# A change to a kernel

A Trainium2 kernel in raw Bass. Each change is traced through the code before it is run; then its result is given, and at the end why.

## The inputs

From the reference program:

~~~python
D_MODEL = 2048
BATCH = 1
SEQ = 256
DEPTH = 1
HEAD_DIM = 128
BRANCH_W = D_MODEL // 2
N_BRANCH = 3
NSA_HEADS = BRANCH_W // HEAD_DIM
NSA_KV_HEADS = NSA_HEADS // 4
NSA_GROUP = NSA_HEADS // NSA_KV_HEADS
CMP_BLOCK = 32
CMP_STRIDE = 16
SEL_BLOCK = 64
SEL_TOPK = 16
WINDOW = 512
Q_BLOCK = 128
SEL_QCHUNK = 16
SB_HEADS = BRANCH_W // HEAD_DIM
HG_DK = 128
HG_DV = 128
HG_HEADS = BRANCH_W // HG_DV
HG_CHUNK = 64
D_FF = 256 * ((8 * D_MODEL // 3 + 255) // 256)
CONV_W = 3
REL_BUCKETS = 32
REL_MAX_DIST = 128
EPS = 1e-6
NEG = -1e30
TINY = 1e-30
NSA_Q = NSA_HEADS * HEAD_DIM
NSA_KV = NSA_KV_HEADS * HEAD_DIM
NSA_GATE = 3 * NSA_HEADS
SB_W = SB_HEADS * HEAD_DIM
HG_KW = HG_HEADS * HG_DK
HG_VW = HG_HEADS * HG_DV
SPLIT_SIZES = (NSA_Q,) + (NSA_KV,) * 6 + (NSA_GATE,) + (SB_W,) * 3 + (HG_KW, HG_KW, HG_VW, HG_VW, N_BRANCH * D_MODEL)
IN_COLS = sum(SPLIT_SIZES)
N_HEADS = 4
BRANCH_WIDTH = N_HEADS * HEAD_DIM
N_BRANCHES = 4
DIFF_DIM = HEAD_DIM // 2
IDX_HEADS = 16
def setup_inputs(seed=0):
    out = dict(first_inputs(seed))
    for name, value in second_inputs(seed + 1).items():
        if name != "x":
            out[name + "_2"] = value
    return out
def setup_inputs(seed=0):
    import zlib
    import numpy as np
    out = dict(_drawn_inputs(seed))
    spreads = {}
    factors = {'norm_attn': 3.96,
     'nsa_q_gain': 8.0,
     'nsa_k_gain': 8.0,
     'cmp_pos': 8.0,
     'rel_bias': 7.347,
     'hg_norm_gain': 8.0,
     'norm_ffn': 4.158,
     'conv_b': 4.206,
     'diff_lq1_2': 64.0,
     'diff_lk1_2': 6.183,
     'diff_lq2_2': 42.048,
     'diff_lk2_2': 31.096,
     'diff_subln_w_2': 42.788,
     'norm_w_2': 3.713,
     'fox_b_f_2': 8.0}
    for name, (base, spread) in spreads.items():
        noise = np.random.default_rng([zlib.crc32(name.encode()), seed]).standard_normal(out[name].shape)
        drawn = base * np.exp(spread * noise) if base else spread * noise
        out[name] = jnp.asarray(drawn.astype(out[name].dtype))
    for name, factor in factors.items():
        out[name] = (out[name] * factor).astype(out[name].dtype)
    return out
~~~

## The kernel

This version passes the check below. Parts that the changes do not touch are left out, as marked.

~~~python
from contextlib import ExitStack
import math
import concourse.bass as bass
import numpy as np
from concourse import mybir
F32 = mybir.dt.float32
F32R = mybir.dt.float32r
I32 = mybir.dt.int32
ALU = mybir.AluOpType
ACT = mybir.ActivationFunctionType
AX = mybir.AxisListType.X
T = 256
P = 128
D = 2048
KT = D // P
HEADS = 8
KV = 2
HEADS2 = 4
# ... lines 19 to 21 left out
CMP_L = 32
IDX_HEADS = 16
TOPK = T // 4
EPS = 1e-6
# ... lines 26 to 42 left out
N_SB1 = 8
N_HG = 32
N_CW = 4
WOVEN = (0, 1, 0, 0, 1, 0)
# ... lines 47 to 71 left out
def use(n):
    if n < B_WOVEN + len(WOVEN):
        return n - WOVEN[:max(0, n - B_WOVEN)].count(0)
# ... lines 75 to 77 left out
def stream_index(n):
    if isinstance(n, int) and B_WOVEN <= n < B_WOVEN + len(WOVEN):
        k = n - B_WOVEN
        return (B_WOVEN, B_SB2)[sum(WOVEN[:k])] if WOVEN[k] else B_CW + WOVEN[:k].count(0)
    return n
C_ONES, C_EPS = 0, P
C_ID = C_EPS + 1
C_NEGGE, C_NEG1, C_LE, C_SBM = (C_ID + i * P for i in range(1, 5))
C_HGM = C_SBM + SEG
C_GT = C_HGM + 7 * P
C_ROW = C_GT + P
N_CONST = C_ROW + 1
V_ATTN, V_FFN, V_N2, V_FIN = 0, 16, 32, 48
V_QG, V_KG, V_HG, V_SUB = 64, 65, 68, 69
V_CONV = 70
V_POS = V_CONV + 4 * 2 * FT
V_W2 = V_POS + 2 * CMP_L
V_BF = V_W2 + 2 * P
V_LAM = V_BF + HEADS2
N_VEC = V_LAM + 4
# ... lines 98 to 102 left out
def build(nc, wstream, xT_d, const_d, vec_d, tab_d, hot_d, out):
# ... lines 104 to 108 left out
    with ExitStack() as ctx:
        base = (nc.sbuf_base + 63) // 64 * 64
        TILE = T * 4
# ... lines 112 to 115 left out
        o_ar = o_hl + KT * TILE
        o_small = o_ar + 92 * TILE
        top = [o_small]
        def at(name, shape, offset, dt=F32):
            return nc.alloc_sbuf_tensor_at(name, shape, dt, offset=offset)
        def small(name, cols, dt=F32):
            t = at(name, [P, cols], top[0], dt)
            top[0] += (cols * 4 + 31) // 32 * 32
            return t
# ... lines 125 to 129 left out
        XR = at("XR", [P, KT, T], o_hh)
        A = at("arena", [P, 92, T], o_ar)
        SCR = at("scratch", [P, KT * T], o_ar + 76 * TILE)
        XT = at("XT", [P, KT, T], o_ar + 76 * TILE)
        GL = at("GL", [P, KT * T], o_hl)
        XT1 = A[:, 8:24, :]
        XT2 = A[:, 0:16, :]
# ... lines 137 to 143 stand in the diff
        ACTH, ACTL = ACTX[:, 0, :, :], ACTX[:, 1, :, :]
        cbuf = at("cbuf", [P, 2, 2, T], o_ar + 88 * TILE)
        YH = at("YH", [P, 16, T], o_ar + 40 * TILE, F32R)
        YL = at("YL", [P, 16, T], o_ar + 58 * TILE, F32R)
        XG = [XT, A[:, 72:88, :], GL[:, :].rearrange("p (k t) -> p k t", t=T), XT2]
        U_STEP = (16, 32, 36)
        UX = [at(f"UX{i}", [P, KT + d, T], o_ar + a * TILE, F32R) for i, (a, d) in enumerate(zip((40, 24, 8), U_STEP))]
        UH = [u[:, 0:KT, :] for u in UX]
        UL = [u[:, d:d + KT, :] for u, d in zip(UX, U_STEP)]
        NM = [XG[0], XG[1], A[:, 60:76, :], A[:, 40:56, :]]
# ... lines 154 to 159 stand in the diff
        gates = small("gates", T)
        gate6 = small("gate6", HEADS * 6)
        gtmp = small("gtmp", 64)
        sc = small("sc", 32)
        st = small("st", 32)
        kc = small("kc", 32)
        vc = small("vc", T)
        gl = small("gl", 64 * 5)
        fsig = [gates, vc]
        tm = small("tm", 2 * 32)
        lsf = small("lsf", 5 * 8)
        sel = small("sel", 24)
        top8 = small("top8", 16)
        lam = small("lam", 16)
        gring = [[SCR[:, 3072 + i * T:3072 + (i + 1) * T] for i in range(4)],
                 [A[:, 56, :], A[:, 57, :], gates[:, :], vc[:, :]]]
        assert top[0] <= nc.sbuf_usable_end, (top[0], nc.sbuf_usable_end)
        sqsum, sqt = gates, vc
        def C(c, n=P):
            return cst[:, c:c + n]
        ones, ident = C(C_ONES), C(C_ID)
        gps = [ctx.enter_context(nc.psum_tensor(f"gemm{i}", [P, 512], F32)) for i in range(2)]
        M = ctx.enter_context(nc.psum_tensor("mix", [P, 6, 512], F32))
        OUT_AT = (0, 1, 2, 4, 8, 12, KT)
        def token_half(h):
            return slice(h * P, h * P + P)
# ... lines 186 to 194 left out
        def halves(bank):
            return bank.rearrange("p (c t) -> p t c", c=2)
        names = """gains_in ones_in const_in tab_in bias_rows bias_evac row_out bias_out
 sq_ready sq_sum acc_ready xg_ready xg_h xg_l f_taps hp_ready rstd_ready ss_ready ln_ready fin_out hh_ready h_ready
 fin_sq warm_zero hi_ready lo_ready hi_piece lo_piece x_high x_low gemm_done evac_done
 act_step dve_step g0_sig
 nsa_qk blk_f blk_h blk_l gelu_act gelu_dve
# ... lines 202 to 208 stand in the diff
 z_sig v2_t v2_done fox_mm tm_c fs_ln fs_ls fs_lb fs_bias
# ... lines 210 to 216 stand in the diff
        gate_in = [ctx.enter_context(nc.semaphore(f"gate_in{i}")) for i in range(3)]
        piece_in = [[ctx.enter_context(nc.semaphore(f"piece_in{n}{q}")) for q in range(3)] for n in range(3)]
# ... lines 219 to 221 left out
        class Step:
            def __init__(self, eng, sem):
                self.eng, self.sem, self.n, self.it, self.per = eng, sem, 0, 0, 0
            def mark(self, ins):
                ins.then_inc(self.sem, 1)
                self.n += 1
                return ins
            def hold(self):
                self.eng.wait_ge(self.sem, self.n + self.it * self.per)
# ... lines 231 to 271 left out
        def tiles(a, b):
            return A[:, a:b, :].rearrange("p a t -> p (a t)")
# ... lines 274 to 310 left out
        def _(sp):
            def load(n, slot):
                sp.dma_start(raw[slot][:, :], pick(wstream, stream_index(n))).then_inc(raw_in[slot], 16)
            def reload(n, slot, turn, i, j):
                sp.wait_ge(s["gemm_done"], n + 1)
                load(n + RING, slot)
            def spill(layer, first, u0):
                def body(n, slot, turn, i, j):
                    reload(n, slot, turn, i, j)
                    sp.wait_ge(s["evac_done"], i + (u0 + 1))
                    sp.dma_start(pick(gate_d, i + first), gring[layer][j % 4]).then_inc(gate_out[j % 4], 16)
                return body
            def load_x(a, b, sem):
                sp.dma_start(XT[:, a:b, :], xT_d[:, a:b, :]).then_inc(sem, 16)
            def load_piece(n, k):
                sp.dma_start(raw[n][:, fourth(k)], wstream[n][:, fourth(k)]).then_inc(piece_sem(n, k), 16)
            load_x(0, 2, x_in[0])
            sp.dma_start(vec[:, 0:V_QG], vec_d[:, 0:V_QG]).then_inc(s["gains_in"], 16)
# ... lines 329 to 335 left out
            load_piece(2, 2)
            load_piece(2, 3)
            sp.dma_start(raw[3][:, 0:1024], wstream[3][:, 0:1024]).then_inc(half_in, 16)
            sp.dma_start(raw[3][:, 1024:2048], wstream[3][:, 1024:2048]).then_inc(raw_in[3], 16)
            sp.dma_start(cst[:, 0:C_ID], const_d[:, 0:C_ID]).then_inc(s["ones_in"], 16)
            blocks(sp, 0, RING, reload)
            sp.dma_start(vec[:, V_QG:], vec_d[:, V_QG:]).then_inc(s["const_in"], 16)
            sp.dma_start(cst[:, C_ID:], const_d[:, C_ID:]).then_inc(s["const_in"], 16)
            blocks(sp, RING, B_WOVEN - 2 * RING, reload)
            for n in range(B_WOVEN - RING, B_WOVEN + len(WOVEN) + 1):
                reload(n, n % RING, n // RING, 0, 0)
            blocks(sp, B_WOVEN + len(WOVEN) + 1, B_G - B_WOVEN - len(WOVEN) - 1, reload)
            blocks(sp, B_G, 2 * N_G, spill(0, 0, use(B_G)))
            blocks(sp, B_G0, B_G2 - B_G0, reload)
            blocks(sp, B_G2, 4 * N_G, spill(1, 2 * N_G, use(B_G2)))
            blocks(sp, B_Y2, N_BLOCKS - RING - B_Y2, reload)
            for k, (a, b) in enumerate(zip(OUT_AT, OUT_AT[1:])):
                sp.wait_ge(s["fin_out"], k + 1)
                sp.dma_start(out[P * a:P * b, :].rearrange("(k p) t -> p k t", p=P), NM[3][:, a:b, :]
                             ).then_inc(s["out_done"], 16)
            sp.wait_ge(s["out_done"], (len(OUT_AT) - 1) * 16)
# ... lines 357 to 439 left out
        def _(pe):
# ... lines 441 to 456 left out
            def project(n0, count, mh, ml, fresh=None):
                u0 = use(n0)
                def body(n, slot, turn, i, j):
                    pe.wait_ge(s["lo_ready"], n + 1)
                    u, bank = u0 + i, (u0 + j) % 2
# ... lines 462 to 502 left out
            def advance(count, fresh=None):
                project(at[0], count, hk, xk, fresh=fresh)
                at[0] += count
            def norm_sums(r):
                bank = sums[r]
                if r != 0:
                    pe.wait_ge(s["acc_ready"], r)
                    ins = pe.matmul(bank, ones, sqsum[:, :], start=True, stop=r != 2)
                if r in (0, 2):
                    pe.wait_ge(s["ones_in"], 16)
                    pe.wait_ge(s["sq_sum"], 5 if r == 0 else 8)
                    ins = pe.matmul(bank, ones, SQ[r][:, 0, :], start=r == 0, stop=True)
                ins.then_inc(s["ss_ready"], 1)
            def early(r, n0, began, count):
                for j in range(began, began + count):
# ... lines 518 to 523 left out
                    if j > (7 if r == 0 else 5):
                        pe.wait_ge(s["evac_done"], use(n0) + j - (7 if r == 0 else 5))
# ... lines 526 to 531 stand in the diff
            for i in range(N_WARM):
                pe.matmul(M[:, 5, 0:T], A[:, 20, 0:P], A[:, 20, :], start=True, stop=True)
            def piece(n, q):
                pe.wait_ge(*piece_done("lo", n, q))
# ... lines 536 to 546 left out
            for k in range(KT):
                if k % 8 == 0:
                    pe.wait_ge(*half_done("lo", k // 8))
# ... lines 550 to 563 left out
                ins = pe.matmul(gps[u % 2][0:56, :].rearrange("p (c t) -> p c t", c=2), whi[n % RING][:, k * P:k * P + 56], xk(k),
                                start=k == 0, stop=k == KT - 1)
# ... lines 566 to 578 stand in the diff
                j = b // 2
                for i in range(BT):
                    l = (b % 2) * BT + i
                    h = M[0:64, 0, j * P:(j + 1) * P]
                    pe.matmul(h, blkX[:, j, l, :], whi[n % RING][:, cols(i)], start=l == 0, stop=False)
                    ins = pe.matmul(h, blkX[:, j, l, :], wlo[n % RING][:, cols(i)], start=False, stop=l == CMP_L - 1)
# ... lines 585 to 612 left out
            pe.wait_ge(s["head_sq"], 2)
            pe.matmul(M[:, 0, 0:30], ones, gl[:, 0:30], start=True, stop=True).then_inc(s["head_ss"], 1)
# ... lines 615 to 618 left out
            pe.wait_ge(s["nsa_qk"], 1)
# ... lines 620 to 693 left out
            ins.then_inc(s["hgv_t"], 1)
            advance(1)
            for lv in range(8):
# ... lines 697 to 707 stand in the diff
                if lv:
                    pe.wait_ge(s["hg_a"], lv)
                for h in range(HEADS):
                    w = slice(h * P, h * P + P)
                    ins = pe.matmul(M[:, (4 if lv == 7 else 0) + h // 4, (h % 4) * P:(h % 4) * P + P], KS[:, w], QS[:, w],
                                    start=True, stop=True)
                ins.then_inc(s["hg_c"] if lv == 7 else s["hg_s"], 1)
            advance(1)
            pe.wait_ge(s["hg_a"], 8)
            pe.wait_ge(s["hg_cc"], 1)
            cross = tiles(16, 20)
            for h in range(HEADS):
                o, w = M[:, h // 2, (h % 2) * T:(h % 2) * T + T], slice(h * P, h * P + P)
                pe.matmul(o[:, 0:P], A[:, 60 + h, 0:P], AA0[:, w], start=True, stop=True)
                pe.matmul(o[:, P:T], A[:, 60 + h, 0:P], cross[:, w], start=True, stop=False)
                ins = pe.matmul(o[:, P:T], A[:, 60 + h, P:T], AA1[:, w], start=False, stop=True)
            ins.then_inc(s["hg_o"], 1)
# ... lines 725 to 731 stand in the diff
                pe.wait_ge(s["o_l"], n + 1)
                branch(B_Y + n * N_Y, OX[n % 2])
# ... lines 734 to 803 left out
            pe.matmul(M[:, 5, 0:2], ones, lam[:, 0:2], start=True, stop=True).then_inc(s["fox_mm"], 1)
# ... lines 805 to 846 left out
            for i in range(4 * HEADS2):
# ... lines 848 to 857 left out
                advance(1)
# ... lines 859 to 865 stand in the diff
                    pe.wait_ge(s["att_out"], HEADS + i)
# ... lines 867 to 900 left out
        def _(act):
            me = Step(act, s["act_step"])
            f = act.activation
            def split(n, slot, turn):
                act.wait_ge(raw_in[slot], (turn + 1) * 16)
                f(whi[slot][:, :], raw[slot][:, :], ACT.Copy).then_inc(s["hi_ready"], 1)
# ... lines 907 to 929 left out
            def advance(count):
                while count:
                    first, end, take = [x for x in stages if x[0] <= at[0] < x[1]][0]
                    n = min(count, end - at[0])
                    plain(at[0], n, take(at[0] - first))
                    at[0] += n
                    count -= n
            def root(r):
                act.preload_act_table_set("sqrt_and_others")
                act.wait_ge(s["ss_ready"], r + 1)
                f(rstd[:, :], sums[r], ACT.Sqrt, bias=cst[:, C_EPS:C_EPS + 1], scale=1.0 / D).then_inc(s["ln_ready"], 1)
            def high(r, k):
                act.wait_ge(s["hp_ready"], 4 * r + k + 1)
                c = slice(4 * k, 4 * k + 4)
                f(HH[:, c, :], NM[r][:, c, :], ACT.Copy).then_inc(s["hh_ready"], 1)
            def early_high(r, count, c):
                act.wait_ge(s["xg_ready"], count)
                f(UH[r][:, c, :], XG[r][:, c, :], ACT.Copy).then_inc(s["xg_h"], 1)
# ... lines 948 to 959 left out
            def high_piece(n, q):
                act.wait_ge(piece_sem(n, q), 16)
                f(whi[n][:, fourth(q)], raw[n][:, fourth(q)], ACT.Copy).then_inc(piece_done("hi", n, q)[0], 1)
# ... lines 963 to 979 left out
            for h in range(2):
                act.wait_ge(raw_in[3] if h else half_in, 16)
                c = slice(1024 * h, 1024 * h + 1024)
                f(whi[3][:, c], raw[3][:, c], ACT.Copy).then_inc(half_done("hi", h)[0], 1)
            def square(k):
                f(SQ[0][:, 4 * k:4 * k + 4, :], XT[:, 4 * k:4 * k + 4, :], ACT.Square).then_inc(s["sq_ready"], 1)
            square(0)
            square(1)
            split(4, 0, 1)
            square(2)
            square(3)
            act.wait_ge(s["ones_in"], 16)
            split(5, 1, 1)
            act.wait_ge(s["bias_rows"], 1)
            f(brow[0:N_BROW, :], M[0:N_BROW, 0, :], ACT.Copy).then_inc(s["bias_evac"], 1)
            split(6, 2, 1)
            root(0)
            early(0, 0)
            at[0] = EARLY[0]
# ... lines 999 to 1017 stand in the diff
            f(tiles(18, 20), M[:, 3, :], ACT.Copy).then_inc(s["vt_done"], 1)
# ... lines 1019 to 1024 left out
            f(gl[:, 256:316], M[:, 5, 0:60], ACT.Copy).then_inc(s["gelu_act"], 1)
# ... lines 1026 to 1029 left out
            f(gl[:, 0:30], kc[:, 0:30], ACT.Square).then_inc(s["head_sq"], 1)
            advance(1)
            act.wait_ge(s["head_ss"], 2)
            me.link(f(gl[:, 64:94], M[:, 0, 0:30], ACT.Ln, bias=cst[:, C_EPS:C_EPS + 1], scale=1.0 / P))
            f(gl[:, 64:94], gl[:, 64:94], ACT.Exp, scale=-0.5).then_inc(s["head_rstd"], 1)
# ... lines 1035 to 1044 left out
            for h in range(HEADS):
# ... lines 1046 to 1049 left out
                f(PC.rearrange("p (t q) -> p t q", t=2), M[0:N_CMP, 4:6, SEG:512], ACT.Copy).then_inc(s["att_ptc"], 1)
# ... lines 1051 to 1054 left out
                f(A[:, h, :], M[:, 3, 0:T], ACT.Copy).then_inc(s["att_out"], 1)
            act.wait_ge(s["row_out"], 16)
            act.wait_ge(s["sbv_t"], 1)
            f(tiles(36, 44), M[:, 0:4, :].rearrange("p a b -> p (a b)"), ACT.Copy).then_inc(s["sbv_done"], 1)
# ... lines 1059 to 1069 left out
            for h in range(HEADS):
# ... lines 1071 to 1077 left out
                f(A[:, 20 + h, :], M[:, b + 1, 0:T], ACT.Copy).then_inc(s["sb_out"], 1)
# ... lines 1079 to 1086 left out
            ins.then_inc(s["hg_k"], 1)
            advance(1)
            me.hold()
            f(SCR[:, 0:2048], SCR[:, 0:2048], ACT.Ln, bias=1.0).then_inc(s["hg_ln"], 1)
            act.wait_ge(s["hgv_t"], 1)
            f(tiles(60, 68), M[:, 0:4, :].rearrange("p a b -> p (a b)"), ACT.Copy).then_inc(s["hgv_done"], 1)
            advance(2)
            def decays(lv):
                m = 1 << lv
                act.wait_ge(s["hg_x0"], lv + 1)
                if lv == 7:
                    f(QS, HF[:, HALF:2 * HALF], ACT.Exp)
                else:
# ... lines 1100 to 1105 stand in the diff
                decays(lv)
                advance(HG_STEP - 1)
            act.wait_ge(s["hg_c"], 1)
            f(tiles(16, 20), M[:, 4:6, :].rearrange("p a b -> p (a b)"), ACT.Copy).then_inc(s["hg_cc"], 1)
# ... lines 1110 to 1112 left out
            for t in range(2):
                o = M[:, 0:4, :].rearrange("p a b -> p (a b)").rearrange("p (h t) -> p h t", t=T)
                ins = f(heads_of(tiles(44, 52), t), o[:, :, t * P:t * P + P], ACT.Copy)
# ... lines 1116 to 1122 stand in the diff
                      bias=cst[:, C_EPS:C_EPS + 1], scale=1.0 / P))
            advance(1)
            me.hold()
            f(tiles(36, 44), tiles(36, 44), ACT.Exp, scale=-0.5).then_inc(s["head_rstd"], 1)
            def operand(n):
# ... lines 1128 to 1132 left out
                f(OH[n % 2][:, :, :], A[:, o:o + 8, :], ACT.Copy).then_inc(s["o_h"], 1)
# ... lines 1134 to 1137 left out
            def merged_high(sem, done, mg, i, w):
                act.wait_ge(sem, done)
                f(HH[:, w * i:w * i + w, :], A[:, mg + w * i:mg + w * i + w, :], ACT.Copy).then_inc(s["mg_h"], 1)
# ... lines 1141 to 1174 left out
            def xg_high(n, bank, i, j, it):
                act.wait_ge(s["xg_ready"], i + 1)
                f(pick_tile(UH[1], i), pick_tile(XG[1], i), ACT.Copy).then_inc(s["xg_h"], 1)
# ... lines 1178 to 1195 left out
            def hi(pair, b):
                act.wait_ge(s["f_act"], pair + 1)
                dst = ACTH[:, pair, :] if isinstance(pair, int) else ACTH[:, bass.ds(pair, 1), :].rearrange("p o t -> p (o t)")
                f(dst, cbuf[:, b, 0, :], ACT.Copy).then_inc(s["f_hi"], 1)
# ... lines 1200 to 1226 left out
            f(SQ[2][:, 0:4, :], XR[:, 8:12, :], ACT.Square).then_inc(s["sq_ready"], 1)
            early_high(2, KT + 4, slice(12, 16))
            f(SQ[2][:, 4:8, :], XR[:, 12:16, :], ACT.Square).then_inc(s["sq_ready"], 1)
# ... lines 1230 to 1233 left out
            for r in range(2):
                act.wait_ge(s["v2_t"], r + 1)
                for i in range(2):
                    v = (8, 20, 32, 44)[2 * r + i]
                    f(tiles(v, v + 4), M[:, 2 * i:2 * i + 2, :].rearrange("p a b -> p (a b)"), ACT.Copy).then_inc(s["v2_done"], 1)
# ... lines 1239 to 1243 left out
            f(tmv[:, :, 16:20], M[:, 4, 0:64].rearrange("p (t c) -> p t c", t=2)[:, :, 16:20], ACT.Copy).then_inc(s["tm_c"], 1)
# ... lines 1245 to 1260 left out
            def y_high(b):
                act.wait_ge(s["y_f"], Y_ORDER.index(b) + 1)
                f(YH[:, 4 * b:4 * b + 4, :], A[:, 58 + 4 * b:62 + 4 * b, :], ACT.Copy).then_inc(s["y_h"], 1)
# ... lines 1264 to 1272 left out
            for i in range(4 * HEADS2):
# ... lines 1274 to 1276 left out
                f(SCR[:, 3072:3072 + SEG], M[:, 2, 0:SEG], ACT.Copy).then_inc(s["att_ptc"], 1)
# ... lines 1278 to 1281 left out
                f(A[:, b0 + i % HEADS2, :], M[:, 3, 0:T], ACT.Copy).then_inc(s["att_out"], 1)
# ... lines 1283 to 1285 left out
                        f(z_gate(b), z_tiles(b), ACT.Sigmoid).then_inc(s["z_sig"], 1)
                if i == 2 * HEADS2:
# ... lines 1288 to 1294 stand in the diff
                    f(SCR[:, 0:1024], M[:, 4:6, :].rearrange("p a b -> p (a b)"), ACT.Sqrt,
                      bias=cst[:, C_EPS:C_EPS + 1], scale=1.0 / P).then_inc(s["head_rstd"], 1)
# ... lines 1297 to 1321 left out
        def _(dve):
            me = Step(dve, s["dve_step"])
            tt, ts, stt = dve.tensor_tensor, dve.tensor_scalar, dve.scalar_tensor_tensor
            def split(n, slot, turn):
                dve.wait_ge(s["hi_ready"], n + 1)
                if isinstance(n, int) and n == N_NSA - 1:
                    w = whi[slot][:, :].rearrange("p (k c) -> p k c", c=P)
                    r = raw[slot][:, :].rearrange("p (k c) -> p k c", c=P)
                    tt(w[:, :, 32:56], r[:, :, 0:24], w[:, :, 0:24].bitcast(F32), ALU.subtract).then_inc(s["lo_ready"], 1)
                    return
                tt(wlo[slot][:, :], raw[slot][:, :], whi[slot][:, :].bitcast(F32), ALU.subtract).then_inc(s["lo_ready"], 1)
# ... lines 1333 to 1356 left out
            def woven(n, u0, i, j):
                k = n - B_WOVEN
                if WOVEN[k]:
                    dve.wait_ge(s["gemm_done"], n + 1)
                    join(tile(20 + N_SB1 - 1 + sum(WOVEN[:k])), gps[use(n) % 2][:, :]).then_inc(s["evac_done"], 1)
# ... lines 1362 to 1397 left out
            def advance(count):
                while count:
                    first, end, take = [x for x in stages if x[0] <= at[0] < x[1]][0]
                    n = min(count, end - at[0])
                    plain(at[0], n, use(at[0]), take(at[0] - first))
                    at[0] += n
                    count -= n
# ... lines 1405 to 1420 left out
            def low(r, k):
                dve.wait_ge(s["hh_ready"], 4 * r + k + 1)
                c = slice(4 * k, 4 * k + 4)
                tt(HL[:, c, :], NM[r][:, c, :], HH[:, c, :].bitcast(F32), ALU.subtract).then_inc(s["h_ready"], 1)
            def early_low(r, count, c):
                dve.wait_ge(s["xg_h"], count)
                tt(pick_tiles(UL[r], c), pick_tiles(XG[r], c), pick_tiles(UH[r], c).bitcast(F32), ALU.subtract).then_inc(s["xg_l"], 1)
# ... lines 1428 to 1455 left out
            def square_up(r, x, i):
                me.hold()
                me.link(tt(sqsum[:, :], sqsum[:, :], sqt[:, :], ALU.add))
                me.mark(tt(sqt[:, :], x, x, ALU.mult))
# ... lines 1460 to 1464 left out
            def no_squares():
                dve.memset(sqt[:, :], 0.0)
                me.mark(dve.memset(sqsum[:, :], 0.0))
# ... lines 1468 to 1473 stand in the diff
            dve.wait_ge(s["gains_in"], 16)
            def low_piece(n, q):
                dve.wait_ge(*piece_done("hi", n, q))
                c = fourth(q)
                tt(wlo[n][:, c], raw[n][:, c], whi[n][:, c].bitcast(F32), ALU.subtract).then_inc(piece_done("lo", n, q)[0], 1)
            def x_low(i):
                dve.wait_ge(*x_done("xg_h", "x_high", i))
                stt(UL[0][:, i, :], XT[:, i, :], gain(0, i), UH[0][:, i, :].bitcast(F32), ALU.mult, ALU.subtract
# ... lines 1482 to 1493 left out
            for h in range(2):
                dve.wait_ge(*half_done("hi", h))
                c = slice(1024 * h, 1024 * h + 1024)
                tt(wlo[3][:, c], raw[3][:, c], whi[3][:, c].bitcast(F32), ALU.subtract).then_inc(half_done("lo", h)[0], 1)
# ... lines 1498 to 1506 left out
            split(5, 1, 1)
# ... lines 1508 to 1510 left out
            split(6, 2, 1)
# ... lines 1512 to 1514 left out
            advance(4)
# ... lines 1516 to 1528 stand in the diff
                dst = blkF[:, j, :, 0:30].rearrange("p l (g n) -> p l g n", g=KV)
                for g in range(KV):
                    for lh in range(2):
                        view = src[:, g, 16 * lh:16 * lh + 16 * N_CMP].rearrange("p (n l) -> p l n", l=16)
# ... lines 1533 to 1543 stand in the diff
            me.link(tt(x, x, M[0:30, 0, 0:T], ALU.add))
            me.link(tt(x2, x, x, ALU.mult))
# ... lines 1546 to 1561 left out
            dve.wait_ge(s["head_rstd"], 2)
            stt(kc[:, 0:30], kc[:, 0:30], vec[:, V_KG:V_KG + 1], gl[:, 64:94], ALU.mult, ALU.mult).then_inc(s["cmp_ready"], 1)
# ... lines 1564 to 1566 left out
            def nsa_logits(h):
# ... lines 1568 to 1573 left out
                stt(sc[:, 16:23], M[:, 2, 16:23], SCALE, bt[:, T + 31:SEG:16], ALU.mult, ALU.add).then_inc(s["att_logit"], 1)
# ... lines 1575 to 1596 left out
            def logs(h):
# ... lines 1598 to 1600 left out
                tt(lm, lm, cst[:, C_SBM:C_SBM + SEG], ALU.mult).then_inc(s["sb_lm"], 1)
# ... lines 1602 to 1604 left out
            for h in range(HEADS):
                aa = sb_buf(h)[3]
                dve.wait_ge(s["sb_a"], h + 1)
                stt(aa, aa, 3e38, cst[:, C_SBM:C_SBM + SEG], ALU.min, ALU.mult).then_inc(s["sb_am"], 1)
# ... lines 1609 to 1616 left out
            dve.wait_ge(s["hg_ln"], 1)
# ... lines 1618 to 1621 left out
            def to_seam(lv):
# ... lines 1623 to 1628 left out
                ins.then_inc(s["hg_x0"], 1)
            to_seam(0)
            advance(1)
            for lv in range(8):
                m = 1 << lv
                if lv:
                    dve.wait_ge(s["hg_s"], lv)
                    to_seam(lv)
                    mask = cst[:, C_HGM + (lv - 1) * P:C_HGM + lv * P].bitcast(I32).unsqueeze(1).to_broadcast([P, HEADS, P])
                    dve.copy_predicated(by_head(AA0), mask, by_head(M[:, 0:2, :].rearrange("p a b -> p (a b)"))).then_inc(s["hg_a"], 1)
                    dve.wait_ge(s["hg_a"], lv)
                if lv == 7:
                    mask = C(C_GT).bitcast(I32).unsqueeze(1).to_broadcast([P, HEADS, P])
                    me.link(dve.copy_predicated(by_head(AA1), mask, by_head(AA0)))
                    tt(by_head(AA0), by_head(AA0), C(C_LE).unsqueeze(1).to_broadcast([P, HEADS, P]), ALU.mult).then_inc(s["hg_a"], 1)
                advance(1)
                if lv == 0:
                    dve.wait_ge(s["hg_k"], 1)
                    tt(SCR[:, 0:2048], HK, HQ, ALU.mult).then_inc(s["hg_kq"], 1)
                dve.wait_ge(s["hg_x1"], lv + 1)
                if lv == 7:
                    tt(KS, KS, HK[:, 0:HALF], ALU.mult)
                    tt(QS, QS, HQ[:, HALF:2 * HALF], ALU.mult).then_inc(s["hg_x2"], 1)
                else:
# ... lines 1653 to 1658 stand in the diff
                    for aa, b in ((AA0, 2), (AA1, 4)):
# ... lines 1660 to 1666 stand in the diff
            tt(tiles(44, 52), tiles(44, 52), tiles(68, 76), ALU.mult).then_inc(s["hg_out"], 1)
            dve.wait_ge(s["hg_out"], 1)
            def operand(n):
                o = (0, 20, 44)[n]
                dve.wait_ge(s["o_h"], n + 1)
                tt(OL[n % 2][:, :, :], A[:, o:o + 8, :], OH[n % 2][:, :, :].bitcast(F32), ALU.subtract).then_inc(s["o_l"], 1)
# ... lines 1673 to 1691 left out
            def merged_low(done, mg, i, w):
                dve.wait_ge(s["mg_h"], done)
                tt(HL[:, w * i:w * i + w, :], A[:, mg + w * i:mg + w * i + w, :],
                   HH[:, w * i:w * i + w, :].bitcast(F32), ALU.subtract).then_inc(s["mg_l"], 1)
            def residual(r, x):
                def take(n, u0, i, j):
# ... lines 1698 to 1701 left out
                    bank = gps[(u0 + j) % 2]
                    me.link(tt(d, d, bank[:, T:2 * T], ALU.add))
                    tt(d, d, bank[:, 0:T], ALU.add).then_inc(s["evac_done"], 1)
# ... lines 1705 to 1746 left out
            def taps(u, i, j, pair):
# ... lines 1748 to 1753 left out
                stt(c[:, 2:T], product[:, 0:T - 2], col(0), c[:, 2:T], ALU.mult, ALU.add).then_inc(s["f_taps"], 1)
# ... lines 1755 to 1763 left out
            def ffn_low(pair, b):
# ... lines 1765 to 1767 left out
                tt(l, cbuf[:, b, 0, :], h.bitcast(F32), ALU.subtract).then_inc(s["f_lo"], 1)
# ... lines 1769 to 1782 left out
            def down_tile(half, c):
# ... lines 1784 to 1787 left out
                d, bank = XR[:, 8 * half + c, :], down_bank(c)
                me.link(tt(d, d, bank[:, T:2 * T], ALU.add))
                tt(d, d, bank[:, 0:T], ALU.add).then_inc(s["xd_done"], 1)
# ... lines 1791 to 1824 left out
            lv = vec[:, V_LAM:V_LAM + 4].rearrange("p (a b) -> p a b", b=2)
            tt(lam[:, 0:2], lv[:, :, 0], lv[:, :, 1], ALU.mult).then_inc(s["lam_p"], 1)
# ... lines 1827 to 1829 left out
            tt(lsf[:, 0:8].rearrange("p (t h) -> p t h", t=2), tmv[:, :, 16:20],
               vec[:, V_BF:V_BF + 4].unsqueeze(1).to_broadcast([P, 2, 4]), ALU.add).then_inc(s["fs_ln"], 1)
# ... lines 1832 to 1838 left out
            stt(ls, lsf[:, 0:8], 0.0, lsf[:, 16:24], ALU.min, ALU.subtract).then_inc(s["fs_ls"], 1)
# ... lines 1840 to 1850 left out
            for h in range(HEADS2):
                o = M[:, h // 2, (h % 2) * T:(h % 2) * T + T]
                fb = foxb(h)
                stt(fb[:, 0:T], o, lsf[:, 36 + h:37 + h], mask[:, 0:T], ALU.add, ALU.add).then_inc(s["fs_bias"], 1)
                stt(fb[:, T:SEG], o[:, 0:P], lsf[:, 32 + h:33 + h], mask[:, T:SEG], ALU.add, ALU.add).then_inc(s["fs_bias"], 1)
            advance(1)
            acc = SCR[:, 768:768 + SEG]
            for h in range(IDX_HEADS):
# ... lines 1859 to 1866 left out
                stt(acc[:, T:SEG], r[:, T:SEG], w0, prev[:, T:SEG], ALU.mult, ALU.add).then_inc(s["ix_acc"], 1)
# ... lines 1868 to 1911 left out
            def y_low(b):
                dve.wait_ge(s["y_h"], Y_ORDER.index(b) + 1)
                w = slice(4 * b, 4 * b + 4)
                tt(YL[:, w, :], A[:, 58 + 4 * b:62 + 4 * b, :], YH[:, w, :].bitcast(F32), ALU.subtract).then_inc(s["y_l"], 1)
            logits(0)
            for i in range(4 * HEADS2):
# ... lines 1918 to 1922 left out
                for t, w in enumerate((slice(0, T), slice(T, SEG))):
                    ins = ts(E[:, w], E[:, w], st[:, 16 + t:17 + t], None, ALU.mult)
                if kind == 2:
                    me.link(ins)
                    for t, (a, b) in enumerate(((0, T), (T, SEG))):
# ... lines 1928 to 1933 stand in the diff
                if i in (HEADS2, HEADS2 + 1):
# ... lines 1935 to 1944 left out
                if i in (3 * HEADS2 + 1, 3 * HEADS2 + 2):
                    b = i - 3 * HEADS2 - 1
                    dve.wait_ge(s["head_rstd"], 4)
# ... lines 1948 to 2003 left out
def _constants():
    c = np.zeros((P, N_CONST), np.float32)
    i = np.arange(P)
    r, q = i[:, None], i[None, :]
    c[:, C_ONES:C_ONES + P] = 1.0
    c[:, C_ID:C_ID + P] = r == q
    c[:, C_NEGGE:C_NEGGE + P] = -1.0 * (r >= q)
    c[:, C_NEG1:C_NEG1 + P] = -1.0
    c[:, C_LE:C_LE + P] = r <= q
    c[:, C_SBM:C_SBM + T] = r < np.arange(T)[None, :]
    c[:, C_SBM + T:C_SBM + SEG] = r < q
    for lv in range(7):
        m = 1 << lv
        c[:, C_HGM + lv * P:C_HGM + (lv + 1) * P] = (r // (2 * m) == q // (2 * m)) & (r // m != q // m)
    c[:, C_GT:C_GT + P] = r > q
    c[:, C_ROW] = i >= CMP_L - 1
# ... lines 2020 to 2034 left out
def kernel(**inputs):
# ... lines 2036 to 2072 left out
    vec = np.zeros((P, N_VEC), np.float32)
# ... lines 2074 to 2097 left out
    ins = {"wstream": stream, "xT": np.ascontiguousarray(a["x"][0].reshape(T, KT, P).transpose(2, 1, 0)),
           "consts": const, "vecs": vec, "tables": tab, "onehot": hot}
# ... lines 2100 to 2105 left out
~~~

## The check

Each version is built for the chip and then run in the instruction-level simulator with its race detector on. The run must end, and the outputs must be finite and agree with the reference within bounds. A version can fail by a data race, a semaphore race, a deadlock, NaN or inf, wrong values, a read of memory that it has not written, or a refusal by the build. The simulator fills memory that was never written with NaN and refuses most reads of bytes that still belong to an earlier tile.

## Change 1, to the kernel above

~~~diff
--- before.py
+++ after.py
@@ -137,7 +137,13 @@
         hot = A[:, 72:74, :].rearrange("p a b -> p (a b)")
         brow = A[:, 74:76, :].rearrange("p a b -> p (a b)")
         blkF = at("blkF", [P, 2, CMP_L, 32], o_ar + 60 * TILE)
-        blkX = at("blkX", [P, 2, CMP_L, 64], o_ar + 76 * TILE, F32R)
+        blkX = at("blkX", [P, 2, CMP_L, 64], o_ar + 40 * TILE, F32R)
+        SCRR = at("scratch_r", [P, KT * T], o_ar + 76 * TILE, F32R)
+        nsa_hi = at("nsa_hi", [P, 12 * T], o_ar + 28 * TILE, F32R)
+        diag_hi = at("diag_hi", [P, 8 * T], o_ar + 44 * TILE, F32R)
+        hg_hi = at("hg_hi", [P, 8 * T], o_ar + 28 * TILE, F32R)
+        hg_lo = at("hg_lo", [P, 8 * T], o_ar + 36 * TILE, F32R)
+        diff_hi = at("diff_hi", [P, 4 * T], o_ar + 4 * TILE, F32R)
         OX = [at(f"OX{i}", [P, 16, T], o_ar + a * TILE, F32R) for i, a in ((0, 28), (1, 0))]
         OH, OL = [x[:, 0:8, :] for x in OX], [x[:, 8:16, :] for x in OX]
         ACTX = at("ACTX", [P, 2, FT, T], o_ar, F32R)
@@ -154,6 +160,7 @@
         SQ = [A[:, 24:40, :], None, A[:, 24:32, :]]
         cst = small("cst", N_CONST)
         vec = small("vec", N_VEC)
+        ones_r = at("ones_r", [P, P], o_small, F32R)
         tab = small("tab", N_BROW)
         btile = [small(f"btile{i}", SEG) for i in range(2)]
         rstd = small("rstd", T)
@@ -202,7 +209,7 @@
  cmp_ready cmp_mm vt_done gexp gate_ready
  bias_in0 bias_in1
  sb_q sbv_t sbv_done sb_z sb_lg sb_lm sb_r sb_a sb_am sb_o sb_out
- hg_ln hg_k hg_kq hg_d hgv_t hgv_done hg_x0 hg_x1 hg_x2 hg_s hg_a hg_c hg_cc
+ hg_ln hg_k hg_kq hg_kl hg_d hgv_t hgv_done hg_x0 hg_x1 hg_x2 hg_s hg_a hg_c hg_cc
  hg_o hg_ge hg_out
  o_h o_l y_second g_sig y_done y2_out y2_sum mg_h mg_l x_back x_saved
  c_id f_exp f_act f_hi f_lo dn_tile xd_done x2_saved x2_back
@@ -210,7 +217,7 @@
  ik_copied ix_s ix_r ix_acc lam_p lam_e
  y_f y_h y_l out_done
  att_s att_logit att_max att_exp att_p att_pt att_ptc att_o att_out
- head_sq head_ss head_rstd""".split()
+ head_sq sum_hi head_ss head_rstd""".split()
         s = {n: ctx.enter_context(nc.semaphore(n)) for n in names}
         x_in = [ctx.enter_context(nc.semaphore(f"x_in{i}")) for i in range(5)]
         gate_out = [ctx.enter_context(nc.semaphore(f"gate_out{i}")) for i in range(4)]
@@ -526,6 +533,9 @@
                     for k in range(KT):
                         ins = mm2(early_bank(r, j), cols(k), UH[r][:, k, :], ux(r, k), n % RING, k == 0, k == KT - 1)
                     ins.then_inc(s["gemm_done"], 1)
+            def sum_parts(bank, hi, lo):
+                pe.matmul(bank, ones_r[:, :], hi, start=True, stop=False)
+                return pe.matmul(bank, ones_r[:, :], lo, start=False, stop=True)
             def turn(ps, src, n=P, p0=0):
                 return pe.transpose(ps, src, ident[p0:p0 + n, p0:p0 + n])
             pe.wait_ge(s["warm_zero"], 1)
@@ -566,13 +576,15 @@
             ins.then_inc(s["gemm_done"], 1)
             at[0] += 1
             pe.wait_ge(s["const_in"], 32)
-            advance(2)
+            advance(3)
             pe.wait_ge(s["head_sq"], 1)
             for b in range(6):
-                ins = pe.matmul(M[:, b, :], ones, SCR[:, b * 512:(b + 1) * 512], start=True, stop=True)
+                c = slice(b * 512, (b + 1) * 512)
+                ins = sum_parts(M[:, b, :], nsa_hi[:, c], SCRR[:, c])
             ins.then_inc(s["head_ss"], 1)
-            advance(N_SB1 - 3)
+            advance(N_SB1 - 4)
             pe.wait_ge(s["blk_l"], 2)
+            pe.wait_ge(s["head_rstd"], 1)
             for b in range(N_CW):
                 n = at[0]
                 pe.wait_ge(s["lo_ready"], n + 1)
@@ -697,11 +709,12 @@
                 if lv == 0:
                     advance(HG_STEP - 1)
                     pe.wait_ge(s["hgv_done"], 1)
-                    pe.wait_ge(s["hg_kq"], 1)
+                    advance(2)
+                    pe.wait_ge(s["hg_kl"], 1)
                     for b in range(4):
-                        ins = pe.matmul(M[:, 2 + b, :], ones, SCR[:, b * 512:(b + 1) * 512], start=True, stop=True)
+                        c = slice(b * 512, (b + 1) * 512)
+                        ins = sum_parts(M[:, 2 + b, :], diag_hi[:, c], SCRR[:, c])
                     ins.then_inc(s["hg_d"], 1)
-                    advance(2)
                 else:
                     advance(HG_STEP)
                 pe.wait_ge(s["hg_x2"], lv + 1)
@@ -725,7 +738,8 @@
             advance(3)
             pe.wait_ge(s["head_sq"], 3)
             for b in range(4):
-                ins = pe.matmul(M[:, b, :], ones, tiles(36 + 2 * b, 38 + 2 * b), start=True, stop=True)
+                c = slice(b * 512, (b + 1) * 512)
+                ins = sum_parts(M[:, b, :], hg_hi[:, c], hg_lo[:, c])
             ins.then_inc(s["head_ss"], 1)
             advance(B_Y - at[0])
             for n in range(3):
@@ -859,7 +873,8 @@
                 if i == 3 * HEADS2:
                     pe.wait_ge(s["head_sq"], 4)
                     for b in range(2):
-                        ins = pe.matmul(M[:, 4 + b, :], ones, SCR[:, b * 512:b * 512 + 512], start=True, stop=True)
+                        c = slice(b * 512, (b + 1) * 512)
+                        ins = sum_parts(M[:, 4 + b, :], diff_hi[:, c], SCRR[:, c])
                     ins.then_inc(s["head_ss"], 1)
                 pe.wait_ge(s["att_ptc"], HEADS + i + 1)
                 if i:
@@ -999,19 +1014,18 @@
             advance(N_NSA - EARLY[0])
             act.wait_ge(s["const_in"], 32)
             act.wait_ge(s["evac_done"], use(B_SB))
-            f(SCR[:, 0:2048], tiles(0, 8), ACT.Square)
-            f(SCR[:, 2048:2560], tiles(12, 14), ACT.Square)
-            f(SCR[:, 2560:3072], tiles(16, 18), ACT.Square).then_inc(s["head_sq"], 1)
-            advance(3)
+            f(nsa_hi[:, 0:2048], tiles(0, 8), ACT.Square)
+            f(nsa_hi[:, 2048:2560], tiles(12, 14), ACT.Square)
+            f(nsa_hi[:, 2560:3072], tiles(16, 18), ACT.Square).then_inc(s["sum_hi"], 1)
+            advance(4)
+            for j in range(2):
+                act.wait_ge(s["blk_f"], j + 1)
+                f(blkX[:, j, :, 0:32], blkF[:, j, :, :], ACT.Copy).then_inc(s["blk_h"], 1)
             act.wait_ge(s["head_ss"], 1)
             me.link(f(SCR[:, 0:3072], M[:, :, :].rearrange("p a b -> p (a b)"), ACT.Ln,
                       bias=cst[:, C_EPS:C_EPS + 1], scale=1.0 / P))
             f(SCR[:, 0:3072], SCR[:, 0:3072], ACT.Exp, scale=-0.5).then_inc(s["head_rstd"], 1)
-            advance(2)
-            for j in range(2):
-                act.wait_ge(s["blk_f"], j + 1)
-                f(blkX[:, j, :, 0:32], blkF[:, j, :, :], ACT.Copy).then_inc(s["blk_h"], 1)
-            advance(N_SB1 - 6 + len(WOVEN))
+            advance(N_SB1 - 5 + len(WOVEN))
             e = SCR[0:30, 2 * T:3 * T]
             act.wait_ge(s["cmp_mm"], 1)
             f(tiles(14, 16), M[:, 2, :], ACT.Copy)
@@ -1100,6 +1114,8 @@
                     f(qs(m), seconds(HF, m), ACT.Exp)
                 f(KS, KS, ACT.Exp).then_inc(s["hg_x1"], 1)
             decays(0)
+            act.wait_ge(s["hg_kq"], 1)
+            f(diag_hi[:, :], SCR[:, 0:2048], ACT.Copy).then_inc(s["sum_hi"], 1)
             advance(HG_STEP)
             for lv in range(1, 8):
                 advance(1)
@@ -1116,7 +1132,8 @@
             me.mark(ins)
             advance(1)
             me.hold()
-            f(tiles(36, 44), tiles(44, 52), ACT.Square).then_inc(s["head_sq"], 1)
+            f(tiles(36, 44), tiles(44, 52), ACT.Square)
+            f(hg_hi[:, :], tiles(44, 52), ACT.Square).then_inc(s["sum_hi"], 1)
             advance(2)
             act.wait_ge(s["head_ss"], 3)
             me.mark(f(tiles(36, 44), M[:, 0:4, :].rearrange("p a b -> p (a b)"), ACT.Ln,
@@ -1288,7 +1305,8 @@
                     y_high(0)
                 if i == 3 * HEADS2 - 1:
                     act.wait_ge(s["att_out"], HEADS + 3 * HEADS2)
-                    f(SCR[:, 0:1024], tiles(24, 28), ACT.Square).then_inc(s["head_sq"], 1)
+                    f(SCR[:, 0:1024], tiles(24, 28), ACT.Square)
+                    f(diff_hi[:, :], tiles(24, 28), ACT.Square).then_inc(s["sum_hi"], 1)
                 if i == 3 * HEADS2:
                     y_high(3)
                     act.wait_ge(s["head_ss"], 4)
@@ -1468,6 +1486,9 @@
             def summed(r):
                 me.hold()
                 tt(sqsum[:, :], sqsum[:, :], sqt[:, :], ALU.add).then_inc(s["acc_ready"], 1)
+            def rest(dst, src, hi, n):
+                dve.wait_ge(s["sum_hi"], n)
+                return tt(dst, src, hi.bitcast(F32), ALU.subtract)
             def max_rows(dst, src):
                 return dve.tensor_reduce(dst, src, AX, ALU.max)
             dve.memset(A[:, 20, :], 0.0).then_inc(s["warm_zero"], 1)
@@ -1516,13 +1537,13 @@
             dve.wait_ge(s["const_in"], 32)
             tt(sel[:, :], ident[:, 0:24], ident[:, 32:56], ALU.add)
             dve.memset(blkF[:, :, :, 30:32], 0.0)
-            advance(3)
-            dve.wait_ge(s["head_rstd"], 1)
-            for a, b, g in ((0, 8, V_QG), (12, 14, V_KG + 1), (16, 18, V_KG + 2)):
-                o = {0: 0, 12: 2048, 16: 2560}[a]
-                ins = stt(tiles(a, b), tiles(a, b), vec[:, g:g + 1], SCR[:, o:o + (b - a) * T], ALU.mult, ALU.mult)
-            ins.then_inc(s["nsa_qk"], 1)
-            dve.wait_ge(s["nsa_qk"], 1)
+            advance(1)
+            tt(SCR[:, 0:2048], tiles(0, 8), tiles(0, 8), ALU.mult)
+            tt(SCR[:, 2048:2560], tiles(12, 14), tiles(12, 14), ALU.mult)
+            me.mark(tt(SCR[:, 2560:3072], tiles(16, 18), tiles(16, 18), ALU.mult))
+            advance(1)
+            me.hold()
+            rest(SCRR[:, 0:3072], SCR[:, 0:3072], nsa_hi[:, :], 1).then_inc(s["head_sq"], 1)
             advance(1)
             for j in range(2):
                 src = tiles(8 + 2 * j, 10 + 2 * j).rearrange("p (g t) -> p g t", g=KV)
@@ -1533,11 +1554,18 @@
                         pos = vec[:, V_POS + j * CMP_L + 16 * lh:V_POS + j * CMP_L + 16 * lh + 16]
                         ins = tt(dst[:, 16 * lh:16 * lh + 16, g, :], view, pos.unsqueeze(2).to_broadcast([P, 16, N_CMP]), ALU.add)
                 ins.then_inc(s["blk_f"], 1)
-            advance(1)
+            advance(2)
             for j in range(2):
                 dve.wait_ge(s["blk_h"], j + 1)
                 tt(blkX[:, j, :, 32:64], blkF[:, j, :, :], blkX[:, j, :, 0:32].bitcast(F32), ALU.subtract).then_inc(s["blk_l"], 1)
-            advance(N_SB1 - 6 + len(WOVEN))
+            advance(2)
+            dve.wait_ge(s["head_rstd"], 1)
+            for a, b, g in ((0, 8, V_QG), (12, 14, V_KG + 1), (16, 18, V_KG + 2)):
+                o = {0: 0, 12: 2048, 16: 2560}[a]
+                ins = stt(tiles(a, b), tiles(a, b), vec[:, g:g + 1], SCR[:, o:o + (b - a) * T], ALU.mult, ALU.mult)
+            ins.then_inc(s["nsa_qk"], 1)
+            dve.wait_ge(s["nsa_qk"], 1)
+            advance(N_SB1 - 7 + len(WOVEN))
             x, x2, e, G = (SCR[0:30, i * T:(i + 1) * T] for i in range(4))
             dve.wait_ge(s["gemm_done"], B_WOVEN + len(WOVEN))
             me.link(dve.tensor_copy(x, M[32:62, 0, 0:T]))
@@ -1653,6 +1681,8 @@
                     tt(ks(m), ks(m), firsts(HK, m), ALU.mult)
                     tt(qs(m), qs(m), seconds(HQ, m), ALU.mult).then_inc(s["hg_x2"], 1)
                     me.link(tt(seconds(HF, m), seconds(HF, m), seams(m), ALU.add))
+                if lv == 0:
+                    rest(SCRR[:, 0:2048], SCR[:, 0:2048], diag_hi[:, :], 2).then_inc(s["hg_kl"], 1)
                 advance(HG_STEP - 1 if lv else HG_STEP)
                 if lv == 0:
                     dve.wait_ge(s["hg_d"], 1)
@@ -1660,7 +1690,9 @@
                         ins = tt(by_head(aa), by_head(M[:, b:b + 2, :].rearrange("p a b -> p (a b)")),
                                  ident.unsqueeze(1).to_broadcast([P, HEADS, P]), ALU.mult)
                     me.link(ins)
-            advance(5)
+            advance(3)
+            rest(hg_lo[:, :], tiles(36, 44), hg_hi[:, :], 3).then_inc(s["head_sq"], 1)
+            advance(2)
             dve.wait_ge(s["hg_ge"], 1)
             dve.wait_ge(s["head_rstd"], 3)
             me.link(stt(tiles(44, 52), tiles(44, 52), vec[:, V_HG:V_HG + 1], tiles(36, 44), ALU.mult, ALU.mult))
@@ -1928,6 +1960,8 @@
                         ins = stt(E[:, a:b], E[:, SEG + a:SEG + b], st[:, 18 + t:19 + t], E[:, a:b], ALU.mult, ALU.add)
                 ins.then_inc(s["att_p"], 1)
                 advance(2)
+                if i == 3 * HEADS2:
+                    rest(SCRR[:, 0:1024], SCR[:, 0:1024], diff_hi[:, :], 4).then_inc(s["head_sq"], 1)
                 if i + 1 < 4 * HEADS2:
                     logits(i + 1)
                 advance(1)
~~~

### Trace

1. Diff inventory, in order.
- Buffers: `blkX` moves from tile 76 to tiles 40..56. `SCRR` aliases `SCR`. New: `nsa_hi` 28..40, `diag_hi` 44..52, `hg_hi` 28..36, `hg_lo` 36..44, `diff_hi` 4..8.
- `ones_r` at `o_small`, F32R.
- Semaphores `hg_kl` and `sum_hi` added.
- PE: `sum_parts`; four ones-sums become hi+lo pairs. NSA counts become 3 and N_SB1-4, plus a wait on `head_rstd`. The level-0 `advance(2)` moves ahead of the diagonal sum.
- ACT: `nsa_hi` squares, `advance(4)`, blkX high copies earlier, last count N_SB1-5; `diag_hi` copy; `hg_hi` and `diff_hi` squares.
- DVE: `rest`; NSA squares; `nsa_qk` later, with new counts; `hg_kl`; `advance(5)` split 3+2; the diff rest.

2. `ones_r`: `cst` is the first small allocation printed after `top = [o_small]`, and C_ONES is 0, so `ones_r` covers the 128 columns of 1.0. The first DMA of `cst` signals `ones_in`, which PE waits for in `norm_sums(0)` long before any `sum_parts`. The value 1.0 loses nothing by rounding. The bytes are written in time.

3. Does `sum_parts` accumulate correctly? The first matmul starts and the second stops on the same full 512-column bank, before the next bank begins. Each pair is one group in one 2 KiB bank, and the Trainium skill's PSUM page limits an output to exactly that. Sound.

4. `nsa_hi`, tiles 28..40: `SQ[0]` covered 24..40. ACT writes `nsa_hi` after `evac_done` reaches `use(B_SB)`, past the early sums on PE. The woven evacuation writes `tile(20 + N_SB1 - 1 + sum(...))`, which is 27 then 28. Tile 28 is written after a gemm that follows the sums in PE order. Closed.

5. `blkX` in 40..56: the old holder is `UH[0]`. The early gemms that read it precede the same `evac_done` wait. SB evacuation at this point has reached at most 28. Closed on the printed lines.

6. Do the new DVE squares read tiles 0..18 before they land? DVE runs `advance(1)` first, and the split it makes at block B_SB waits `hi_ready`. ACT produces the high part which that split waits for only after `act.wait_ge(s["evac_done"], use(B_SB))`. The read is ordered through ACT. `rest` follows `me.hold()` and `sum_hi` 1, so both its inputs are complete.

7. Waits of the NSA region, with B for B_SB. DVE signals `head_sq` at B+2; PE waits for it at B+3. DVE does `blk_f` at B+3 and ACT copies at B+4, then waits `head_ss`. PE gives `head_ss` at B+3, ACT gives `head_rstd`, and DVE uses it later. Block B+4 on DVE needs an ACT split issued after `head_rstd`, and `head_rstd` depends only on DVE's B+2 work. No cycle to here.

8. Totals of blocks through this region, N_SB1 = 8 and len(WOVEN) = 6.
- PE before: 2 + 5 = 7, then the woven blocks. After: 3 + 4 = 7.
- ACT before: 3 + 2 + 8 = 13. After: 4 + 9 = 13.
- DVE before: 3 + 1 + 1 + 8 = 13. After: 1 + 1, the unchanged 1, then 2, 2, and N_SB1 - 7 + 6 = 7. That is 14.
The old 13 equals 7 + 6 and ends at B_WOVEN + 6, which matches `dve.wait_ge(s["gemm_done"], B_WOVEN + len(WOVEN))` directly after. DVE now takes one block more than ACT before the same point.

9. What does the extra block need? It is index B_WOVEN + 6. The split that DVE makes at this block is of block B_WOVEN + 9, and `split` begins `dve.wait_ge(s["hi_ready"], n + 1)`, hence B_WOVEN + 10. ACT has signalled only B_WOVEN + 9 when it finishes its 13 blocks. ACT then waits `cmp_mm`, copies values, and defines `e = SCR[0:30, 2 * T:3 * T]` for the compression gelu. Its next printed `advance(1)` comes after the square of `kc` that increments `head_sq`.
The gelu input is DVE's: `x`, `x2`, `e`, `G` are built from `M[32:62, 0, 0:T]` after the extra advance. DVE therefore waits for ACT's high part, while ACT appears to wait for DVE's gelu operands. Lines 1019 to 1024 of ACT are left out; an advance there ahead of the gelu step would loosen this particular cycle.

10. If that cycle were loosened, evacuation of the extra block would still need PE's gemm B_WOVEN + 7. PE lines 585 to 612 are left out. Beyond them, no later printed DVE count is lowered: the HG change is 3 + 2 for 5. DVE's `at[0]` stays one block ahead until its `advance(B_G + 1 - at[0])`.

11. HG level 0: ACT now waits `hg_kq` between `decays(0)` and `advance(HG_STEP)`. DVE reaches `hg_kq` after two one-block advances past `to_seam(0)`. ACT has `advance(2)` just before `decays(0)`. Level-loop totals, 8·HG_STEP for ACT and 8·HG_STEP + 2 for DVE, fit an ACT two blocks ahead in the old code.

12. `diag_hi`, `hg_hi`, `hg_lo`: the diagonal sum waits `hg_kl`, DVE's rest waits `sum_hi` 2, and ACT's copy waits `hg_kq`. At the head norm, `rest` waits `sum_hi` 3 and ACT's Ln over 36..44 waits `head_ss` 3, so PE has read both halves. Placement of the HG operands is left out.

13. `diff_hi`: DVE's rest waits `sum_hi` 4 from the trip before, and PE waits `head_sq` 4 at trip 3·HEADS2. Signals match in number.

14. Weighing: buffers and sums hold on the printed lines. The 14-against-13 count on DVE is static and on every schedule makes DVE demand a block whose high part ACT has not produced, at the gelu handoff. The expected first failure is engines waiting on each other for ever.

Verdict before the run: it deadlocks (chance of passing: 9 in 100).

### Result

The version read memory that it had not written, or went out of bounds.

~~~text
RuntimeError: Attempt to read data for sbuf tensor ones_r_86 (id: 43) accessed memory that's potentially conflicting with
  - cst_84 (line 120, 
~~~

## Trying a fix

The message, which is cut after `cst_84 (line 120,`, refuses a read through `ones_r_86` because its bytes conflict with `cst_84`. `ones_r` is placed at `o_small`, the start of `cst`. Only the DMA into `cst[:, 0:C_ID]` writes the ones, and no line writes through `ones_r` before `sum_parts` reads it. Step 2 checked values and timing, not which tensor wrote the bytes. The added `ones_r = at(...)` line, with that reader, sets it off.

The repair must write `ones_r` under its own name, wait for that write on PE, and read the fp32 `ones` through `ones_r` too. An ACT copy in place needs no SBUF space and rounds to F32R.

The other new F32R buffers are written under their own names. Step 8's count of 14 against 13 is a separate slip, mended here.

~~~diff
--- before.py
+++ after.py
@@ -185,5 +185,5 @@
         def C(c, n=P):
             return cst[:, c:c + n]
-        ones, ident = C(C_ONES), C(C_ID)
+        ones, ident = ones_r[:, :].bitcast(F32), C(C_ID)
         gps = [ctx.enter_context(nc.psum_tensor(f"gemm{i}", [P, 512], F32)) for i in range(2)]
         M = ctx.enter_context(nc.psum_tensor("mix", [P, 6, 512], F32))
@@ -218,5 +218,5 @@
  y_f y_h y_l out_done
  att_s att_logit att_max att_exp att_p att_pt att_ptc att_o att_out
- head_sq sum_hi head_ss head_rstd""".split()
+ head_sq sum_hi head_ss head_rstd ones_set""".split()
         s = {n: ctx.enter_context(nc.semaphore(n)) for n in names}
         x_in = [ctx.enter_context(nc.semaphore(f"x_in{i}")) for i in range(5)]
@@ -517,5 +517,5 @@
                     ins = pe.matmul(bank, ones, sqsum[:, :], start=True, stop=r != 2)
                 if r in (0, 2):
-                    pe.wait_ge(s["ones_in"], 16)
+                    pe.wait_ge(s["ones_set"], 1)
                     pe.wait_ge(s["sq_sum"], 5 if r == 0 else 8)
                     ins = pe.matmul(bank, ones, SQ[r][:, 0, :], start=r == 0, stop=True)
@@ -1005,4 +1005,5 @@
             square(3)
             act.wait_ge(s["ones_in"], 16)
+            f(ones_r[:, :], cst[:, C_ONES:C_ONES + P], ACT.Copy).then_inc(s["ones_set"], 1)
             split(5, 1, 1)
             act.wait_ge(s["bias_rows"], 1)
@@ -1566,5 +1567,5 @@
             ins.then_inc(s["nsa_qk"], 1)
             dve.wait_ge(s["nsa_qk"], 1)
-            advance(N_SB1 - 7 + len(WOVEN))
+            advance(N_SB1 - 8 + len(WOVEN))
             x, x2, e, G = (SCR[0:30, i * T:(i + 1) * T] for i in range(4))
             dve.wait_ge(s["gemm_done"], B_WOVEN + len(WOVEN))
~~~

The ones now belong to `ones_r` before PE reads them, and ACT copies them after a wait it already had, so no new cycle shows. DVE returns to 13 blocks, the count of the passing version. Risks are a left-out reader of the ones through `cst`, one more semaphore, and a fault hidden behind the first, such as a left-out reader of the tiles that `diag_hi` or `diff_hi` takes. A pass is somewhat more likely than not. Chance of passing: 62 in 100.

The patched version passed the check.

The check confirms the writer and the new order; the patched version was not run on a chip. For the ones it only quiets the check: ACT writes 1.0 over 1.0, and PE waits for that copy. Nothing of the change is given up. "The repair must ... read the fp32 `ones` through `ones_r` too" holds for a write in place, not for separate storage. No run tested the count alone, so that hunk is not proven.

## Why change 1 failed

The rule comes from the stated check together with the message: bytes last written as one tensor may not, in most reads, be read as another. Before the change the ones had one name: the DMA wrote them as `cst`, and `ones = C(C_ONES)` read them as `cst`. The first read under the new name is likely the NSA pair after `pe.wait_ge(s["head_sq"], 1)`.

No wrong byte is cured. PE had already waited for `ones_in` at 16 in `norm_sums(0)`, and the Trainium skill's DMA page says that the full 16 means the data has landed. A chip would likely read the right ones in the failing version (not run), so only the checker objects to this read.

The trace in hindsight. Step 2 went wrong. It closed with "The bytes are written in time", which settles timing and value but not the name under which the bytes were written. `SCRR`, `nsa_hi`, `diag_hi`, `hg_hi`, `hg_lo` and `diff_hi` each get a write under their own name before PE reads them, and `ones_r` got none. That contrast, with the check's sentence on bytes of an earlier tile, showed the refusal.

Step 14's "buffers and sums hold" inherits the error. Its ranking also fails: the first printed `sum_parts` runs at `head_sq` 1, before DVE reaches the surplus block.

The count in step 8 stands on recount: DVE 1+1+1+2+2+7 = 14 against ACT 4+9 = 13. The patched version does not have it, since `advance(N_SB1 - 8 + len(WOVEN))` takes 6 blocks and brings DVE's total to 13. The hang forecast from it in step 9 rests on left-out lines and was not run.

Step 7 is too narrow where it says that `head_rstd` depends only on DVE's B+2 work. ACT waits for both counts of `blk_f`, which DVE gives at B+3, before it waits for `head_ss`. DVE gives them before it asks for block B+4, so the absence of a cycle there still holds.

To carry over. When a change adds a tensor at an address that another tensor already holds, find a write under the new name before its first read, the last write on those bytes; for most reads, right bytes in time under the old name do not satisfy this checker.
